# A change to a kernel

A Trainium2 kernel in Tile. Each change is traced through the code before it is run; then its result is given, and at the end why.

## The inputs

From the reference program:

~~~python
D_MODEL = 2048
BATCH = 1
SEQ = 256
DEPTH = 1
MIX_WIDTH = D_MODEL
ATTN_WIDTH = MIX_WIDTH // 2
CONV_WIDTH = MIX_WIDTH - ATTN_WIDTH
HEAD_DIM = 128
N_HEADS = ATTN_WIDTH // HEAD_DIM
CONV_GROUP = 128
N_CONV_GROUPS = CONV_WIDTH // CONV_GROUP
CONV_K = 3
IN_WIDTH = 3 * ATTN_WIDTH + 3 * CONV_WIDTH
MOBA_BLOCK = 256
MOBA_TOPK = 3
Q_CHUNK = 32
D_FF = 5632
FFN_CONV_K = 3
EPS = 1e-6
NEG_INF = -1e30
kernel_name = "hybrid_moba_shortconv_convffn_block"
_drawn_inputs = setup_inputs
def setup_inputs(seed: int = 0) -> dict:
    key = jax.random.key(seed)
    ks = jax.random.split(key, 20)
    f32 = jnp.float32
    nrm = lambda k, shape, s: jax.random.normal(k, shape, f32) * s
    gain = lambda k, shape: 1.0 + 0.02 * jax.random.normal(k, shape, f32)
    return {
        "x": jax.random.normal(ks[0], (BATCH, SEQ, D_MODEL), f32),
        "c": jax.random.normal(ks[1], (BATCH, D_MODEL), f32),
        "w_ada": nrm(ks[2], (DEPTH, D_MODEL, 6 * D_MODEL), 0.5 * D_MODEL ** -0.5),
        "b_ada": nrm(ks[3], (DEPTH, 6 * D_MODEL), 0.02),
        "norm1_g": gain(ks[4], (DEPTH, D_MODEL)),
        "w_in": nrm(ks[5], (DEPTH, D_MODEL, IN_WIDTH), D_MODEL ** -0.5),
        "q_norm_g": gain(ks[6], (DEPTH, HEAD_DIM)),
        "k_norm_g": gain(ks[7], (DEPTH, HEAD_DIM)),
        "conv_w": nrm(ks[8], (DEPTH, CONV_K, CONV_WIDTH), CONV_K ** -0.5),
        "conv_b": nrm(ks[9], (DEPTH, CONV_WIDTH), 0.02),
        "attn_out_g": gain(ks[10], (DEPTH, ATTN_WIDTH)),
        "conv_out_g": gain(ks[11], (DEPTH, CONV_WIDTH)),
        "w_out": nrm(ks[12], (DEPTH, MIX_WIDTH, D_MODEL), MIX_WIDTH ** -0.5),
        "norm2_g": gain(ks[13], (DEPTH, D_MODEL)),
        "w_ffn_up": nrm(ks[14], (DEPTH, D_MODEL, 2 * D_FF), D_MODEL ** -0.5),
        "ffn_conv_w": nrm(ks[15], (DEPTH, FFN_CONV_K, 2 * D_FF), FFN_CONV_K ** -0.5),
        "ffn_conv_b": nrm(ks[16], (DEPTH, 2 * D_FF), 0.02),
        "w_ffn_down": nrm(ks[17], (DEPTH, D_FF, D_MODEL), D_FF ** -0.5),
    }
def setup_inputs(seed=0):
    import zlib
    import numpy as np
    out = dict(_drawn_inputs(seed))
    spreads = {}
    factors = {'norm1_g': 7.366,
     'q_norm_g': 8.0,
     'k_norm_g': 8.0,
     'conv_b': 8.0,
     'attn_out_g': 8.0,
     'conv_out_g': 8.0,
     'norm2_g': 8.0,
     'ffn_conv_b': 8.0}
    for name, (base, spread) in spreads.items():
        noise = np.random.default_rng([zlib.crc32(name.encode()), seed]).standard_normal(out[name].shape)
        drawn = base * np.exp(spread * noise) if base else spread * noise
        out[name] = __import__('jax').numpy.asarray(drawn.astype(out[name].dtype))
    for name, factor in factors.items():
        out[name] = (out[name] * factor).astype(out[name].dtype)
    return out
~~~

## The kernel

This version passes the check below. Parts that the changes do not touch are left out, as marked.

~~~python
from contextlib import ExitStack
import concourse.bass as bass
import concourse.tile as tile
from concourse import mybir
from concourse.masks import make_identity
from concourse._compat import with_exitstack
F32 = mybir.dt.float32
F32R = mybir.dt.float32r
AF = mybir.ActivationFunctionType
ALU = mybir.AluOpType
AX = mybir.AxisListType
P = 128
D = 2048
S = 256
NK = D // P
ATT = 1024
HD = 128
NH = 8
DFF = 5632
EPS = 1e-6
# ... lines 21 to 39 stand in the diff
 'hold': [2, 0, 1],
 'evac': [1, 1, 0],
 'sq': [1, 2, 0],
 'tr': [2, 8, 4],
 'part': 0,
 'up': [[1, 3], [0, 3], [0, 3], [1, 2]],
 'gate': [-22, -11, -6, -3],
 'cls': {'att_n': 1,
         'qk_norm': 2,
         'out_norm': 0,
         'cols': 2,
# ... lines 51 to 54 left out
         'spread': 1,
         'conv_m': 2,
         'ffn_cols': 1,
         'h_chunks': 1,
# ... lines 59 to 68 left out
         'evac': 2,
         'qk_stat': 0,
         'load_x': 0,
         'att_t': 0,
         'att_o': 1,
         'gate_down': -1,
         'conv_g': 1,
         'conv_c': 0,
         'evac_in': -1,
# ... lines 78 to 84 stand in the diff
def tile_block(
    ctx: ExitStack,
    tc: tile.TileContext,
    x, c, w_ada, b_ada, norm1_g, w_in, q_norm_g, k_norm_g, conv_w, conv_b,
    attn_out_g, conv_out_g, w_out, norm2_g, w_up, fcw, fcb, w_down, out,
):
    nc = tc.nc
    mm = nc.tensor.matmul
    act = nc.scalar.activation
    V = nc.vector
    const = ctx.enter_context(tc.tile_pool(name="const", bufs=1))
    sb = ctx.enter_context(tc.tile_pool(name="sb", bufs=1))
    ps = ctx.enter_context(tc.tile_pool(name="ps", bufs=1, space=bass.MemoryType.PSUM))
    ctx.enter_context(tc.manual_schedule())
    def bank(name):
        return ps.tile([P, 512], F32, tag="b", bufs=8, name=name)
    def t2k(name, dt=F32):
        return sb.tile([P, 512], dt, tag="t2k", bufs=N_T2K, name=name)
    def t1k(name, dt=F32):
# ... lines 104 to 110 stand in the diff
        at = 0
        for src, r in srcs:
            nc.scalar.dma_start(t[at:at + r, :], src.rearrange("(r p) -> r p", p=P))
            at += r
        return t, n
    vc, _ = rows("vc", [(c[0], 16)])
    ident = const.tile([P, P], F32, name="ident")
    make_identity(nc, ident)
    ones = const.tile([P, P], F32, name="ones")
    nc.vector.memset(ones, 1.0)
    c32 = const.tile([P, P], F32, name="c32")
    nc.vector.memset(c32, 1.0 / 32.0)
    mask = const.tile([P, 384], F32, name="mask")
# ... lines 124 to 128 left out
    def to_cols(v, n, name):
        p = bank("pv_" + name)
        nc.tensor.transpose(p[:, :n], v[:n, :], ident[:n, :n])
        t = const.tile([P, n], F32, name=name)
        V.tensor_copy(t, p[:, :n])
        return t
    def rsqrt_a(ss, n, scale):
        m, t = small(n, "rsm"), small(n, "rst")
        V.tensor_scalar(m, ss, scale, EPS, op0=ALU.mult, op1=ALU.add)
        act(t, m, AF.Sqrt)
        return m, t
    def rsqrt_b(r, m, t):
        V.reciprocal(out=r, in_=t)
        V.scalar_tensor_tensor(out=t, in0=r, scalar=-0.5, in1=r, op0=ALU.mult, op1=ALU.mult)
        V.tensor_tensor(out=t, in0=t, in1=m, op=ALU.mult)
        V.scalar_tensor_tensor(out=r, in0=t, scalar=1.5, in1=r, op0=ALU.add, op1=ALU.mult)
# ... lines 145 to 149 left out
    def load_next():
        if pending:
            t = sb.tile([P, 4, 512], F32, tag="raw", bufs=N_RAW, name="raw")
            pending.pop(0)(t)
            ready.append(t)
    def take():
        t = ready.pop(0)
        return t
    def w_load(w, k0, nk, cols):
        def issue(t):
            if len(cols) == 1:
                a, n = cols[0]
                nc.sync.dma_start(
                    t[:, :nk, :n], w[0, k0 * P:(k0 + nk) * P, a:a + n].rearrange("(k p) f -> p k f", p=P))
            else:
                at = 0
                for a, n in cols:
                    nc.sync.dma_start(
                        t[:, :nk, at:at + n],
                        w[0, k0 * P:(k0 + nk) * P, a:a + n].rearrange("(k p) f -> p k f", p=P))
                    at += n
        return issue
    splits, halfway = [], []
    def split_hi(nk):
        t = take()
        hi = sb.tile([P, 4, 512], F32R, tag="hi", bufs=N_HL, name="hi")
        act(hi[:, :nk], t[:, :nk], AF.Copy)
        halfway.append((t, hi, nk))
    def split_lo():
        t, hi, nk = halfway.pop(0)
        lo = sb.tile([P, 4, 512], F32R, tag="lo", bufs=N_HL, name="lo")
        V.tensor_tensor(out=lo[:, :nk], in0=t[:, :nk], in1=hi[:, :nk].bitcast(F32), op=ALU.subtract)
        splits.append((hi, lo))
        load_next()
    csil = const.tile([P, NK], F32, name="csil")
    crep = const.tile([P, NK, 32], F32, name="crep")
    A1 = const.tile([P, NK], F32, name="A1")
    B1 = const.tile([P, NK], F32, name="B1")
# ... lines 188 to 195 stand in the diff
            self.acc = None
        def want(self, r):
            a = self.part * D + self.c0 * P
            k0 = r * self.rows
            def issue(t):
                nc.sync.dma_start(self.view(t), w_ada[0, k0 * P:(k0 + self.rows) * P, a:a + self.n]
                                  .rearrange("(k p) f -> p k f", p=P))
            return issue
        def view(self, t):
            return t.rearrange("p a b -> p (a b)").rearrange("p (k f) -> p k f", f=self.n)
# ... lines 206 to 232 stand in the diff
        def evac(self):
            if self.pe:
                ev = t2k(f"adae{self.part}_{self.c0}")[:, :self.n]
# ... lines 236 to 258 stand in the diff
                V.tensor_tensor(out=(B1 if self.part == SH1 else B2)[:, s], in0=z, in1=b, op=ALU.add)
            else:
                A, g = (A1, g1n) if self.part == SC1 else (A2, g2n)
# ... lines 262 to 271 stand in the diff
        tasks.setdefault(i, []).append((CFG["cls"].get(f.__name__, 0), f, a))
    done = set()
    hT = {}
    pacc = {}
    mainp = {}
    QK = ["q0", "k0", "v0", "q1", "k1", "v1"]
    CV = ["c0", "x0", "g0", "c1", "x1", "g1"]
# ... lines 279 to 285 stand in the diff
        if first:
            mainp[key] = [bank(f"m{key}{t}") for t in range(2)]
        order = [(k, t) for t in range(2) for k in range(nk)] if by_t else [(k, t) for k in range(nk) for t in range(2)]
        for k, t in order:
            o = mainp[key][t]
            a, b = (v[:, t * P:(t + 1) * P] for v in kts[k])
            mm(o, a, hi[:, k], start=(first and k == 0), stop=False)
            mm(o, a, lo[:, k], start=False, stop=False)
            mm(o, b, hi[:, k], start=False, stop=(last and k == nk - 1))
    def evac_in(f, si):
        for t in range(2):
            p = mainp[f, si][t]
            if si == len(SLICES) - 1:
                done.add(f)
            if si == 0:
                pacc[f, t] = t2k(f"pa_{f}{t}")
                act(pacc[f, t], p, AF.Copy)
# ... lines 303 to 316 stand in the diff
    N_IN = len(slots)
    mixT = {}
    x1, x1T = {}, {}
    ss2 = const.tile([P, 4, 2], F32, name="ss2")
# ... lines 321 to 329 stand in the diff
            y = t2k(f"y{f}{t}")
            V.scalar_tensor_tensor(out=y, in0=mainp["A", f][t], scalar=rAC["A"][:, t:t + 1], in1=gB[G1, f],
                                   op0=ALU.mult, op1=ALU.mult)
            V.tensor_tensor(out=x1[t, f], in0=y, in1=x1[t, f], op=ALU.add)
    def evac_c(f):
        assert "ea" in done and "part" in done
        done.add(f"ev{f}")
        for t in range(2):
            y = t2k(f"z{f}{t}")
            V.scalar_tensor_tensor(out=y, in0=mainp["C", f][t], scalar=rAC["C"][:, t:t + 1], in1=gB[G1, f],
                                   op0=ALU.mult, op1=ALU.mult)
            V.tensor_tensor(out=x1[t, f], in0=y, in1=x1[t, f], op=ALU.add)
    ya = {}
    def hold_a(f):
        for t in range(2):
            ya[t, f] = t2k(f"y{f}{t}")
            act(ya[t, f], mainp["A", f][t], AF.Copy, scale=rAC["A"][:, t:t + 1])
    def evac_out(f):
        done.add(f"ev{f}")
        for t in range(2):
            y = ya[t, f]
            V.scalar_tensor_tensor(out=y, in0=mainp["C", f][t], scalar=rAC["C"][:, t:t + 1], in1=y,
                                   op0=ALU.mult, op1=ALU.add)
            V.tensor_tensor(out=y, in0=y, in1=gB[G1, f], op=ALU.mult)
            V.tensor_tensor(out=x1[t, f], in0=y, in1=x1[t, f], op=ALU.add)
    def sq_out(f):
        assert f"ev{f}" in done
        done.add(f"sq{f}")
        for t in range(2):
            act(t2k("x1s"), x1[t, f], AF.Square, accum_out=ss2[:, f, t:t + 1])
    def tr_out(f):
        assert f"ev{f}" in done
        done.add(f"tr{f}")
        for h in range(2):
            p = bank(f"x1t{f}{h}")
            for k in range(2):
                for t in range(2):
                    nc.tensor.transpose(p[:, k * 256 + t * P:k * 256 + (t + 1) * P],
                                        x1[t, f][:, (2 * h + k) * P:(2 * h + k + 1) * P], ident)
            x1T[f * 2 + h] = t2k(f"x1T{f}{h}")
            act(x1T[f * 2 + h], p, AF.Copy)
    def ss_part():
        assert {"sq0", "sq1", "sq2"} <= done
        done.add("part")
        V.tensor_reduce(out=ss2[:, 3], in_=ss2[:, :3].rearrange("p f t -> p t f"), axis=AX.X, op=ALU.add)
        V.tensor_scalar(ss2[:, 3], ss2[:, 3], 1.0 / D, EPS, op0=ALU.mult, op1=ALU.add)
        act(small(2, "pre"), ss2[:, 3], AF.Sqrt)
    seq = [(g, part, k) for part, k0 in (("A", 0), ("C", 8)) for k in (k0, k0 + 4) for g in (0, 1)]
    seq += [(g, part, k) for g in (2, 3) for part, k0 in (("A", 0), ("C", 8)) for k in (k0, k0 + 4)]
    for n, (f, part, k) in enumerate(seq):
        def go(hi, lo, part=part, f=f, k=k, tf=n == len(seq) - 1):
            mm_tok((part, f), hi, lo, [halves(mixT[k + j]) for j in range(4)], 4, k % 8 == 0, k % 8 == 4, tf)
        slots.append((w_load(w_out, k, 4, [(f * 512, 512)]), 4, go))
        i = len(slots)
        if f < 3 and k == 4:
            at(i + CFG["hold"][f], hold_a, f)
        elif f < 3 and k == 12:
            at(i + CFG["evac"][f], evac_out, f)
            at(i + CFG["sq"][f], sq_out, f)
            at(i + CFG["tr"][f], tr_out, f)
        elif f == 3 and k == 4:
            at(i, evac_a, f)
            at(i + CFG["part"], ss_part)
    N_OUT = len(slots)
# ... lines 394 to 400 stand in the diff
        V.scalar_tensor_tensor(out=m, in0=q, scalar=1.0 / D, in1=ss2[:, 3], op0=ALU.mult, op1=ALU.add)
        act(q, m, AF.Sqrt)
        rsqrt_b(r, m, q)
        d = t1k("n2d")
        for t in range(2):
            V.tensor_scalar(d[:, t * P:(t + 1) * P], ident, r[:, t:t + 1], None, op0=ALU.mult)
        p = bank("n2b")
        mm(p[:, :256], ones, d, start=True, stop=True)
        h2_chunks(range(16), p[:, :256])
    def h2_chunks(ks, rB):
        ts = {}
        for n in range(len(ks) + 1):
            if n < len(ks):
                k = ks[n]
                xt = x1T[k // 2][:, (k % 2) * 256:(k % 2) * 256 + 256]
                t = ts[k] = t1k("h2f")
                V.scalar_tensor_tensor(out=t, in0=xt, scalar=A2[:, k:k + 1], in1=rB, op0=ALU.mult, op1=ALU.mult)
                h2T[k] = t2k(f"h2_{k}", F32R)
                act(h2T[k][:, :256], t, AF.Identity, bias=B2[:, k:k + 1])
            if n:
                k = ks[n - 1]
# ... lines 422 to 427 left out
    def up_sum(grp):
        new = grp not in ub
        c = [t2k(f"ub{grp}") for _ in range(2)]
        for ft in range(4):
            act(c[ft // 2][:, (ft % 2) * 256:(ft % 2) * 256 + 256], zp[grp][ft][:, 256:], AF.Copy)
# ... lines 433 to 458 left out
    def up_gate(grp):
        g, u = uy.pop(grp)
        V.tensor_tensor(out=g, in0=g, in1=u, op=ALU.mult)
        hi, lo = t2k(f"gh{grp}", F32R), t2k(f"gl{grp}", F32R)
        act(hi, g, AF.Copy)
        V.tensor_tensor(out=lo, in0=g, in1=hi.bitcast(F32), op=ALU.subtract)
# ... lines 465 to 492 left out
    for seg, (ga, gb_) in enumerate(SEGS):
        for ks in ((0, 16),):
            for grp in range(ga, gb_):
                for k in range(ks[0], ks[1], 4):
                    def go(hi, lo, grp=grp, k=k, ks=ks):
                        if k == ks[0]:
                            zp[grp] = [bank(f"z{grp}_{ft}") for ft in range(4)]
                        order = [(j, ft) for ft in range(4) for j in range(4)]
                        if grp == 0:
                            order.sort()
                        for j, ft in order:
                            xt = h2T[k + j]
                            first, last = k + j == ks[0], k + j == ks[1] - 1
                            o = zp[grp][ft]
                            wh, wl = hi[:, j, ft * P:(ft + 1) * P], lo[:, j, ft * P:(ft + 1) * P]
                            if last:
                                mm(o[:, :256], wl, xt[:, :256], start=False, stop=False)
                            mm(o, wh, xt, start=first, stop=last)
                            if not last:
                                mm(o[:, :256], wl, xt[:, :256], start=False, stop=False)
                    slots.append((w_load(w_up, k, 4, [(grp * 256, 256), (DFF + grp * 256, 256)]), 4, go))
                at(len(slots), up_sum, grp)
                at(len(slots) + CFG["up"][seg][0], up_conv, grp)
                at(len(slots) + CFG["up"][seg][1], up_gate, grp)
        ka, kb = 2 * ga, 2 * gb_
        if seg == len(SEGS) - 1:
            for f in range(4):
                at(len(slots) + CFG["gate"][f], gate_down, f)
        if seg == 1:
            UP_3 = len(slots)
        cuts = {18: (4, 4, 4, 3, 3), 16: (4, 4, 4, 4), 14: (4, 4, 3, 3), 12: (4, 4, 4), 10: (4, 3, 3), 8: (3, 3, 2), 6: (2, 2, 2)}[kb - ka]
        parts = []
        for f in range(0, 4, 2):
            k = ka
# ... lines 527 to 529 left out
        for f, k, n in parts:
            def go(hi, lo, seg=seg, f=f, k=k, n=n, ka=ka, kb=kb):
                last = k + n == kb
                mm_tok(("D", seg, f), hi, lo, [gT[k + j] for j in range(n)], n, k == ka, last,
                       last and seg == len(SEGS) - 1)
# ... lines 535 to 551 stand in the diff
                k = ks[n]
                xt = xnT[k // 2][:, (k % 2) * 256:(k % 2) * 256 + 256]
                t = ts[k] = t1k("hf")
                if CFG["h_act"]:
                    act(t, xt, AF.Identity, scale=A1[:, k:k + 1], bias=B1[:, k:k + 1])
                else:
                    V.tensor_scalar(t, xt, A1[:, k:k + 1], B1[:, k:k + 1], op0=ALU.mult, op1=ALU.add)
                hT[k] = t2k(f"h{k}", F32R)
                act(hT[k][:, :256], t, AF.Copy)
# ... lines 561 to 568 stand in the diff
    def col(which, t, h):
        return (h // 4) * 16 + (0 if which == "q" else 8) + t * 4 + h % 4
    def qk_stat(f):
        which, half = f[0], int(f[1])
        done.add(f + "s")
        assert f in done
        for t in range(2):
            y = t2k("sqj")
            for j in range(4):
                i = col(which, t, 4 * half + j)
                act(y[:, j * P:(j + 1) * P], pacc[f, t][:, j * P:(j + 1) * P], AF.Square,
                    accum_out=ssq[:, i:i + 1])
# ... lines 581 to 583 left out
    def qk_root(half):
        assert f"q{half}s" in done and f"k{half}s" in done
        rs[half] = rsqrt_a(qk_rs(half)[0], 16, 1.0 / HD)
    def qk_norm(half):
        rsqrt_b(qk_rs(half)[1], *rs[half])
        done.add(f"qk{half}")
        for w in "qk":
            for t in range(2):
                i = col(w, t, 4 * half)
                p3 = pacc[f"{w}{half}", t].rearrange("p (h d) -> p h d", d=HD)
# ... lines 594 to 599 stand in the diff
        for i, w in enumerate("qk"):
            for t in range(2):
                nc.tensor.transpose(p[:, i * 256 + t * P:i * 256 + (t + 1) * P],
                                    pacc[f"{w}{h // 4}", t][:, (h % 4) * P:(h % 4 + 1) * P], ident)
        qT, kT = t1k("qT"), t1k("kT")
        act(qT, p[:, :256], AF.Copy, scale=gq)
        act(kT, p[:, 256:], AF.Copy, scale=gk)
        att[h] = [qT, kT]
    def att_s(h):
        qT, kT = att[h]
        p = bank(f"as{h}")
        mm(p[:, :128], qT[:, :128], kT[:, :128], start=True, stop=True)
        mm(p[:, 128:384], qT[:, 128:], kT, start=True, stop=True)
        s = t2k("s")[:, :384]
        V.tensor_tensor(out=s, in0=p[:, :384], in1=mask, op=ALU.add)
        m, z = small(2, "m"), small(2, "z")
        V.reduce_max(out=m[:, 0:1], in_=s[:, :128], axis=AX.X)
        V.reduce_max(out=m[:, 1:2], in_=s[:, 128:], axis=AX.X)
        V.tensor_scalar(m, m, -SCALE, None, op0=ALU.mult)
        act(s[:, :128], s[:, :128], AF.Exp, bias=m[:, 0:1], scale=SCALE, accum_out=z[:, 0:1])
        act(s[:, 128:], s[:, 128:], AF.Exp, bias=m[:, 1:2], scale=SCALE, accum_out=z[:, 1:2])
        att[h] = s, z
    def att_n(h):
        s, z = att[h]
        r = small(2, "r")
        V.reciprocal(out=r, in_=z)
        V.tensor_scalar(s[:, :128], s[:, :128], r[:, 0:1], None, op0=ALU.mult)
        V.tensor_scalar(s[:, 128:], s[:, 128:], r[:, 1:2], None, op0=ALU.mult)
        att[h] = s
    def att_p(h):
        s = att[h]
        p = bank(f"ap{h}")
        for j in range(3):
            nc.tensor.transpose(p[:, j * P:(j + 1) * P], s[:, j * P:(j + 1) * P], ident)
        pt = t2k("pt")[:, :384]
        act(pt, p[:, :384], AF.Copy)
        att[h] = pt
    def mix_tile(k, src, gcol):
        mixT[k] = t2k(f"mix{k}", F32R)
        q, y = t1k("sq"), t1k("my")
        act(y, src, AF.Copy, scale=gcol)
        act(mixT[k][:, :256], y, AF.Copy)
        act(q, src, AF.Square)
        V.tensor_tensor(out=mixT[k][:, 256:], in0=y, in1=mixT[k][:, :256].bitcast(F32), op=ALU.subtract)
        return q
    def att_o(h):
        assert f"v{h // 4}" in done
        pt = att[h]
        p = bank(f"ao{h}")
        v = [pacc[f"v{h // 4}", t][:, (h % 4) * P:(h % 4 + 1) * P] for t in range(2)]
# ... lines 650 to 665 stand in the diff
        rsqrt(r, s, 2, 1.0 / ATT)
        rAC[w] = r
# ... lines 668 to 681 stand in the diff
        done.add(f"p{half}")
        for t in range(2):
            a, b = pacc[f"c{half}", t], pacc[f"x{half}", t]
            V.tensor_tensor(out=a, in0=a, in1=b, op=ALU.mult)
    def tr_tok(f, h):
        p = bank(f"tr{f}{h}")
        for k in range(2):
            for t in range(2):
                nc.tensor.transpose(p[:, k * 256 + t * P:k * 256 + (t + 1) * P],
                                    pacc[f, t][:, (2 * h + k) * P:(2 * h + k + 1) * P], ident)
        return p
    def conv_c(half, h):
        assert f"p{half}" in done
        p = t2k("cp")
        act(p, tr_tok(f"c{half}", h), AF.Copy)
        for k in range(2):
# ... lines 698 to 700 left out
            act(y, s, AF.Identity, bias=cb[:, i:i + 1], scale=cw[2][:, i:i + 1])
            V.scalar_tensor_tensor(out=y[:, 1:], in0=s[:, :255], scalar=cw[1][:, i:i + 1], in1=y[:, 1:],
                                   op0=ALU.mult, op1=ALU.add)
            V.scalar_tensor_tensor(out=y[:, 2:], in0=s[:, :254], scalar=cw[0][:, i:i + 1], in1=y[:, 2:],
                                   op0=ALU.mult, op1=ALU.add)
            cv[i] = y
    def conv_g(half, h):
        assert f"g{half}" in done
        done.add(f"gm{half}{h}")
        p = tr_tok(f"g{half}", h)
        for k in range(2):
            y = cv[4 * half + 2 * h + k]
            V.tensor_tensor(out=y, in0=p[:, k * 256:(k + 1) * 256], in1=y, op=ALU.mult)
    def conv_m(half, h):
        assert f"gm{half}{h}" in done
        for k in range(2):
            i = 4 * half + 2 * h + k
# ... lines 718 to 735 stand in the diff
        at(max(xl, in_last[f"c{half}"]) + o[0], conv_p, half)
        at(xl + o[1], conv_c, half, 0)
        at(xl + o[2], conv_c, half, 1)
        at(gl + o[3], conv_g, half, 0)
        at(gl + o[4], conv_g, half, 1)
        at(gl + o[5], conv_m, half, 0)
        at(gl + o[6], conv_m, half, 1)
        at(gl + o[7], conv_q, half)
    at(CFG["norms"][1], out_norm, "C", ssC)
    at(CFG["x1"], load_x)
# ... lines 746 to 766 stand in the diff
    v1, n1 = rows("v1", [(norm1_g[0], 16), (norm2_g[0], 16), (conv_w[0, 0], 8), (conv_w[0, 1], 8),
                         (conv_w[0, 2], 8), (conv_b[0], 8), (attn_out_g[0], 8), (conv_out_g[0], 8),
# ... lines 769 to 782 stand in the diff
        for j in range(4):
            act(junk[j], xr[t][:, j * 512:(j + 1) * 512], AF.Square, accum_out=s[:, 4 * t + j:4 * t + j + 1])
    s2 = small(2, "n1t")
    V.tensor_reduce(out=s2, in_=s.rearrange("p (t j) -> p t j", t=2), axis=AX.X, op=ALU.add)
    r1 = small(2, "n1r")
# ... lines 788 to 814 stand in the diff
          enumerate((fcw[0, 0], fcw[0, 1], fcw[0, 2], fcb[0]))]
    fcols = []
    def ffn_cols():
        for k, v in enumerate(vf):
            fcols.append(to_cols(v, 88, f"fc{k}"))
    at(CFG["fcols"], ffn_cols)
    for i in range(len(slots)):
        more = i + LA < len(slots)
        hi_late = i == N_OUT or i in CFG["hi_late"]
        if more and not hi_late:
            split_hi(slots[i + LA][1])
        todo = sorted(tasks.pop(i, []), key=lambda e: e[0])
# ... lines 827 to 829 left out
        if more and hi_late:
            split_hi(slots[i + LA][1])
        if more:
            split_lo()
# ... lines 834 to 836 left out
        hi, lo = splits.pop(0)
        slots[i][2](hi, lo)
        for g, r in extra.get(i, []):
            g.consume(r)
    for i in sorted(tasks):
        for _, f, a in sorted(tasks[i], key=lambda e: e[0]):
            f(*a)
_INS = ['x', 'c', 'w_ada', 'b_ada', 'norm1_g', 'w_in', 'q_norm_g', 'k_norm_g', 'conv_w', 'conv_b',
# ... lines 845 to 847 left out
def kernel(**inputs):
# ... lines 849 to 855 left out
    for name in _INS:
        a = _np.ascontiguousarray(inputs[name])
        arrays[f"in_{name}_dram"] = a
        args.append(nc.dram_tensor(f"in_{name}_dram", a.shape, _mybir.dt.from_np(a.dtype), kind="ExternalInput").ap())
    for i, (shape, dtype) in enumerate(_OUTS):
        dt = _mybir.dt.from_np(_np.dtype(dtype))
        args.append(nc.dram_tensor(f"out_{i}_dram", shape, dt, kind="ExternalOutput").ap())
# ... lines 863 to 867 left out
~~~

## The check

Each version is built for the chip and then run in the instruction-level simulator with its race detector on. The run must end, and the outputs must be finite and agree with the reference within bounds. A version can fail by a data race, a semaphore race, a deadlock, NaN or inf, wrong values, a read of memory that it has not written, or a refusal by the build. The simulator fills memory that was never written with NaN and refuses most reads of bytes that still belong to an earlier tile. Tile gives a tile its slot at its first write; tiles of one tag take their slots in the order in which the code first writes them, while other ready work may be reordered; a deadlock over slots is found when the kernel is built. The race detector takes semaphore waits and drains, with what follows from them, as order. Queue order serves between TensorE's matmuls and transposes, except in the row-tile case below; on another engine it does not order a compute instruction's write after an earlier compute instruction's read, whatever the distance. It also counts as data races, when nothing orders them, two engines on one PSUM bank and 32-partition quadrant, reads included; two matmuls from different row tiles of one tiling mode into one bank and quadrant; and two Pool instructions in which different Q7 cores both read or both write the same 16 partitions, the cores being counted from each operand's start partition. A wait on an engine's compute instruction covers its earlier compute instructions. Most reads of SBUF or PSUM bytes last written under another tensor's name are refused, padding included.

## Change 1, to the kernel above

~~~diff
--- before.py
+++ after.py
@@ -21,19 +21,19 @@
 SCALE = HD ** -0.5
 NEG = -1e30
 SH1, SC1, G1, SH2, SC2, G2 = range(6)
-CFG = {'ada': [[0, 8, False, 10, 14], [0, 4, False, 3, 7], [1, 4, False, 0, 7], [1, 12, True, 23, 4],
-         [4, 0, True, 13, 15], [4, 4, True, 52, 3], [0, 12, False, 25, 9], [2, 0, True, 40, 4],
-         [3, 0, True, 44, 0], [3, 8, True, 31, 3], [4, 8, True, 56, 6], [1, 8, False, 14, 9],
-         [3, 4, True, 39, 3], [2, 12, False, 48, 4], [4, 12, False, 55, 6], [2, 8, True, 46, 2],
-         [2, 4, True, 48, 4], [5, 12, True, 116, 9], [5, 8, False, 110, 10], [5, 4, False, 102, 8],
-         [5, 0, False, 89, 15], [3, 12, True, 35, 5]],
- 'bufs': [47, 10, 5, 3],
+CFG = {'ada': [[1, 2, 256, True, 0, 2], [0, 2, 256, True, 2, 2], [1, 4, 512, False, 3, 6], [0, 4, 512, True, 4, 6],
+         [1, 8, 1024, False, 9, 11], [0, 8, 512, True, 11, 6], [0, 12, 512, True, 14, 6],
+         [2, 0, 1024, False, 22, 14], [2, 8, 1024, False, 30, 18], [4, 0, 512, False, 37, 10], [4, 4, 512, False, 40, 10],
+         [3, 0, 512, False, 46, 10], [3, 4, 512, False, 48, 10], [4, 8, 512, True, 46, 6], [4, 12, 512, True, 50, 6], [3, 8, 512, True, 52, 6],
+         [3, 12, 512, True, 54, 6], [5, 0, 1024, False, 90, 16], [5, 8, 1024, False, 100, 16]],
+ 'bufs': [35, 10, 5, 3, 6],
  'order': ['k0', 'q0', 'k1', 'q1', 'v1', 'v0', 'c0', 'x0', 'g0', 'c1', 'x1', 'g1'],
+ 'pairs': ['k', 'q', 'v', 'c', 'x', 'g'],
  'segs': [8, 5, 5, 4],
- 'heads': [41, 42, 41, 43, 42, 44, 46, 46],
+ 'heads': [36, 37, 38, 39, 40, 41, 42, 43],
  'head_steps': [1, 1, 2, 3, 4],
  'conv': [[1, 2, 2, 3, 3, 3, 4, 6], [0, 1, 3, 3, 2, 3, 3, 4]],
- 'qk': [[1, 2], [1, 1]],
+ 'qk': [[1, 1], [1, 1]],
  'norms': [51, 55],
  'x1': 44,
  'fcols': 12,
@@ -78,7 +78,8 @@
          'qk_root': 0,
          'evac_out': 0},
  'la': 2,
- 'h_act': False,
+ 'h_act': True,
+ 'h_lag': 1,
  'hi_late': [2, 3, 7, 9, 14, 16, 22, 35, 36, 39, 45, 55, 58, 74, 79, 84, 85, 86, 89, 92, 106, 109, 113, 120,
              121, 137, 139, 145, 148, 149, 155, 165, 169, 187, 188, 199]}
 @with_exitstack
@@ -104,7 +105,9 @@
         return sb.tile([P, 256], dt, tag="t1k", bufs=N_T1K, name=name)
     def small(n, name):
         return sb.tile([P, n], F32, tag="small", bufs=16, name=name, padded_shape=[P, 32])
-    N_T2K, N_T1K, N_RAW, N_HL = CFG["bufs"]
+    def t4k(name):
+        return sb.tile([P, 1024], F32, tag="t4k", bufs=N_T4K, name=name)
+    N_T2K, N_T1K, N_RAW, N_HL, N_T4K = CFG["bufs"]
     def rows(name, srcs):
         n = sum(r for _, r in srcs)
         t = const.tile([n, P], F32, name=name)
@@ -188,8 +191,8 @@
     A2 = const.tile([P, NK], F32, name="A2")
     B2 = const.tile([P, NK], F32, name="B2")
     class Ada:
-        def __init__(self, part, c0, pe, n=512):
-            self.part, self.c0, self.pe, self.n = part, c0, pe, n
+        def __init__(self, part, c0, n, pe):
+            self.part, self.c0, self.n, self.pe = part, c0, n, pe
             self.rows = 2048 // n
             self.tiles = NK // self.rows
             self.nch = n // P
@@ -206,27 +209,27 @@
         def consume(self, r):
             t = self.view(take())
             if r == self.tiles - 1 and self.gate():
-                self.bias = t2k(f"gb{self.part}_{self.c0}")
                 a = self.part * D + self.c0 * P
-                nc.sync.dma_start(self.bias[0:1, :], b_ada[0:1, a:a + self.n])
-            if self.pe:
-                if r == 0:
-                    self.acc = bank(f"ada{self.part}_{self.c0}")[:, :self.n]
-                for j in range(self.rows):
+                self.bias = []
+                for i in range(0, self.n, 512):
+                    b = t2k(f"gb{self.part}_{self.c0}")
+                    nc.sync.dma_start(b[0:1, :], b_ada[0:1, a + i:a + i + 512])
+                    self.bias.append(b)
+            if r == 0:
+                what = f"ada{self.part}_{self.c0}"
+                self.acc = (bank(what) if self.pe else t4k(what) if self.n > 512 else t2k(what))[:, :self.n]
+            for j in range(self.rows):
+                i = self.rows * r + j
+                if self.pe:
                     q = 32 * (j % 4)
-                    mm(self.acc[q:q + 32, :], crep[:, self.rows * r + j, :], t[:, j, :],
+                    mm(self.acc[q:q + 32, :], crep[:, i, :], t[:, j, :],
                        start=(r == 0 and j < 4), stop=(r == self.tiles - 1 and j >= self.rows - 4),
                        tile_position=(0, q))
-            else:
-                if r == 0:
-                    self.acc = t2k(f"ada{self.part}_{self.c0}")[:, :self.n]
-                for j in range(self.rows):
-                    i = self.rows * r + j
-                    if i == 0:
-                        V.tensor_scalar(self.acc, t[:, j, :], csil[:, i:i + 1], None, op0=ALU.mult)
-                    else:
-                        V.scalar_tensor_tensor(out=self.acc, in0=t[:, j, :], scalar=csil[:, i:i + 1],
-                                               in1=self.acc, op0=ALU.mult, op1=ALU.add)
+                elif i == 0:
+                    V.tensor_scalar(self.acc, t[:, j, :], csil[:, i:i + 1], None, op0=ALU.mult)
+                else:
+                    V.scalar_tensor_tensor(out=self.acc, in0=t[:, j, :], scalar=csil[:, i:i + 1],
+                                           in1=self.acc, op0=ALU.mult, op1=ALU.add)
             load_next()
         def gate(self):
             return self.part in (G1, G2)
@@ -236,23 +239,27 @@
                 act(ev, self.acc, AF.Copy)
                 self.acc = ev
             if self.gate():
-                a, r = self.acc[0:1, :], self.bias[0:1, :]
-                V.scalar_tensor_tensor(out=a, in0=r, scalar=32.0 if self.pe else 1.0, in1=a,
-                                       op0=ALU.mult, op1=ALU.add)
+                for i, b in enumerate(self.bias):
+                    a = self.acc[0:1, i * 512:(i + 1) * 512]
+                    V.scalar_tensor_tensor(out=a, in0=b[0:1, :], scalar=32.0 if self.pe else 1.0, in1=a,
+                                           op0=ALU.mult, op1=ALU.add)
         def cols(self):
             m = self.nch
-            p = bank(f"adac{self.part}_{self.c0}")
-            for k in range(m):
-                nc.tensor.transpose(p[:, k * P:(k + 1) * P], self.acc[:, k * P:(k + 1) * P], ident)
-            z = small(4, "adaz")[:, :m]
-            if self.pe:
-                V.tensor_reduce(out=z, in_=p[:, :self.n].rearrange("p (k j r) -> p k j r", j=4, r=32)[:, :, :, 0],
-                                axis=AX.X, op=ALU.add)
-            else:
-                for k in range(m):
-                    act(self.acc[:, k * P:(k + 1) * P], p[:, k * P:(k + 1) * P], AF.Copy,
-                        accum_out=z[:, k:k + 1])
-            done.add((self.part, self.c0))
+            z = small(8, "adaz")[:, :m]
+            for h in range(0, m, 4):
+                n = min(4, m - h)
+                p = bank(f"adac{self.part}_{self.c0}")
+                for k in range(n):
+                    nc.tensor.transpose(p[:, k * P:(k + 1) * P], self.acc[:, (h + k) * P:(h + k + 1) * P], ident)
+                if self.pe:
+                    V.tensor_reduce(out=z[:, h:h + n],
+                                    in_=p[:, :n * P].rearrange("p (k j r) -> p k j r", j=4, r=32)[:, :, :, 0],
+                                    axis=AX.X, op=ALU.add)
+                else:
+                    for k in range(n):
+                        act(self.acc[:, (h + k) * P:(h + k + 1) * P], p[:, k * P:(k + 1) * P], AF.Copy,
+                            accum_out=z[:, h + k:h + k + 1])
+            done.update((self.part, self.c0 + k) for k in range(m))
             b = bcol[:, self.part * NK + self.c0:self.part * NK + self.c0 + m]
             s = slice(self.c0, self.c0 + m)
             if self.part in (SH1, SH2):
@@ -262,10 +269,12 @@
                 V.scalar_tensor_tensor(out=z, in0=z, scalar=1.0, in1=b, op0=ALU.add, op1=ALU.add)
                 V.tensor_tensor(out=A[:, s], in0=z, in1=g[:, s], op=ALU.mult)
         def spread(self):
-            p = bank(f"adab{self.part}_{self.c0}")
-            mm(p, c32 if self.pe else ones, self.acc, start=True, stop=True)
-            act(self.acc, p, AF.Copy)
-            gB[self.part, self.c0 // 4] = self.acc
+            for i in range(0, self.n, 512):
+                p = bank(f"adab{self.part}_{self.c0}")
+                a = self.acc[:, i:i + 512]
+                mm(p, c32 if self.pe else ones, a, start=True, stop=True)
+                act(a, p, AF.Copy)
+                gB[self.part, self.c0 // 4 + i // 512] = a
     gB = {}
     slots, tasks, extra = [], {}, {}
     def at(i, f, *a):
@@ -279,7 +288,7 @@
     COL = {"q0": 0, "q1": 1, "k0": 2, "k1": 3, "v0": 4, "v1": 5, "g0": 6, "g1": 7, "c0": 8, "c1": 9,
            "x0": 10, "x1": 11}
     ORDER = CFG["order"]
-    SLICES = [(0, 4), (4, 8), (8, 12), (12, 16)]
+    SLICES = [(0, 2), (2, 4), (4, 8), (8, 16)]
     def halves(v):
         return v[:, :256], v[:, 256:]
     def mm_tok(key, hi, lo, kts, nk, first, last, by_t=False):
@@ -303,14 +312,29 @@
             else:
                 V.tensor_tensor(out=pacc[f, t], in0=p, in1=pacc[f, t], op=ALU.add)
     in_last = {}
+    def pair_load(k, f):
+        def issue(t):
+            nc.sync.dma_start(t.rearrange("p (k h) f -> p k (h f)", k=2),
+                              w_in[0, k * P:(k + 2) * P, COL[f] * 512:COL[f] * 512 + 1024]
+                              .rearrange("(k p) f -> p k f", p=P))
+        return issue
     for si, (ka, kb) in enumerate(SLICES):
+        if kb - ka == 2:
+            for w in CFG["pairs"]:
+                def go(hi, lo, w=w, si=si, ka=ka):
+                    for h in range(2):
+                        mm_tok((f"{w}{h}", si), hi[:, h::2], lo[:, h::2], [halves(hT[ka + j]) for j in range(2)], 2,
+                               True, True)
+                slots.append((pair_load(ka, w + "0"), 4, go))
+                for h in range(2):
+                    at(len(slots), evac_in, f"{w}{h}", si)
+            continue
         for f in ORDER:
-            n = 4 if kb - ka == 4 else 3
-            for k in range(ka, kb, n):
-                first, last = k == ka, k + n == kb
-                def go(hi, lo, f=f, si=si, k=k, n=n, first=first, last=last):
-                    mm_tok((f, si), hi, lo, [halves(hT[k + j]) for j in range(n)], n, first, last)
-                slots.append((w_load(w_in, k, n, [(COL[f] * 512, 512)]), n, go))
+            for k in range(ka, kb, 4):
+                first, last = k == ka, k + 4 == kb
+                def go(hi, lo, f=f, si=si, k=k, first=first, last=last):
+                    mm_tok((f, si), hi, lo, [halves(hT[k + j]) for j in range(4)], 4, first, last)
+                slots.append((w_load(w_in, k, 4, [(COL[f] * 512, 512)]), 4, go))
             at(len(slots), evac_in, f, si)
             if si == len(SLICES) - 1:
                 in_last[f] = len(slots)
@@ -321,9 +345,10 @@
     rAC = {}
     def load_x():
         for t in range(2):
-            for f in range(4):
-                x1[t, f] = t2k(f"x1_{t}{f}")
-                nc.sync.dma_start(x1[t, f], x[0, t * P:(t + 1) * P, f * 512:(f + 1) * 512])
+            for f in range(0, 4, 2):
+                v = t4k(f"x1_{t}{f}")
+                nc.sync.dma_start(v, x[0, t * P:(t + 1) * P, f * 512:(f + 2) * 512])
+                x1[t, f], x1[t, f + 1] = v[:, :512], v[:, 512:]
     def evac_a(f):
         done.add("ea")
         for t in range(2):
@@ -394,7 +419,7 @@
     h2T, gT, zp = {}, {}, {}
     def norm2():
         assert {"tr0", "tr1", "tr2", "tr3"} <= done
-        assert all((part, c) in done for part in (SC2, SH2) for c in (0, 4, 8, 12))
+        assert all((part, c) in done for part in (SC2, SH2) for c in range(16))
         m, q, r = small(2, "n2m"), small(2, "n2q"), small(2, "n2r")
         for t in range(2):
             act(t2k("x1s"), x1[t, 3], AF.Square, accum_out=q[:, t:t + 1])
@@ -535,17 +560,17 @@
             slots.append((w_load(w_down, k, n, [(f * 512, 512)]), n, go))
             if k + n == kb:
                 at(len(slots), evac_down, seg, f)
+    ready_at = {}
     def spread_loads(g, a, span):
         for r in range(g.tiles):
             s = a + r * span // g.tiles
             extra.setdefault(s, []).append((g, r))
         at(s + 1, g.evac)
-        at(s + 2, g.spread if g.part in (G1, G2) else g.cols)
-        if g.part == SH1:
-            at(s + 3, h_chunks, range(g.c0, g.c0 + g.nch))
-    ada_init = [Ada(SC1, 0, True), Ada(SH1, 0, True)]
+        at(s + 2, g.spread if g.gate() else g.cols)
+        ready_at.update({(g.part, g.c0 + k): s + 2 for k in range(g.nch)})
+    ada_init = [Ada(SC1, 0, 256, True), Ada(SH1, 0, 256, True)]
     def h_chunks(ks):
-        assert (SC1, ks[0]) in done and (SH1, ks[0]) in done
+        assert all((part, k) in done for k in ks for part in (SC1, SH1))
         ts = {}
         for n in range(len(ks) + 1):
             if n < len(ks):
@@ -561,8 +586,13 @@
             if n:
                 k = ks[n - 1]
                 V.tensor_tensor(out=hT[k][:, 256:], in0=ts[k], in1=hT[k][:, :256].bitcast(F32), op=ALU.subtract)
-    for part, c0, pe, a, span in CFG["ada"]:
-        spread_loads(Ada(part, c0, pe), a, span)
+    for part, c0, n, pe, a, span in CFG["ada"]:
+        spread_loads(Ada(part, c0, n, pe), a, span)
+    by_slot = {}
+    for k in range(2, NK):
+        by_slot.setdefault(max(ready_at[SC1, k], ready_at[SH1, k]) + CFG["h_lag"], []).append(k)
+    for i, ks in by_slot.items():
+        at(i, h_chunks, ks)
     ssq = const.tile([P, 32], F32, name="ssq")
     rqk = const.tile([P, 32], F32, name="rqk")
     ssA = const.tile([P, 2], F32, name="ssA")
@@ -594,6 +624,7 @@
                 V.tensor_tensor(out=p3, in0=p3, in1=rqk[:, i:i + 4].unsqueeze(2).to_broadcast([P, 4, HD]),
                                 op=ALU.mult)
     att = {}
+    ssC = const.tile([P, 2], F32, name="ssC")
     def att_t(h):
         assert f"qk{h // 4}" in done
         p = bank(f"at{h}")
@@ -650,16 +681,22 @@
         mm(p[:, :256], v[0], pt[:, :256], start=True, stop=False)
         mm(p[:, 128:256], v[1], pt[:, 256:], start=False, stop=True)
         att[h] = (p, mix_tile(h, p[:, :256], gA[:, h:h + 1]))
+    sums = {}
+    def add_square(w, q, first, last):
+        if first:
+            sums[w] = q
+            return
+        V.tensor_tensor(out=sums[w], in0=sums[w], in1=q, op=ALU.add)
+        if last:
+            p = bank("ss" + w)
+            for t in range(2):
+                mm(p[:, t:t + 1], sums[w][:, t * P:(t + 1) * P], ones[:, 0:1], start=True, stop=True)
+            V.tensor_copy(ssA if w == "A" else ssC, p[:, :2])
     def att_q(h):
-        p, q = att.pop(h)
+        _, q = att.pop(h)
         done.add(f"ss{h}")
-        for t in range(2):
-            mm(p[:, 256 + t:257 + t], q[:, t * P:(t + 1) * P], ones[:, 0:1], start=True, stop=True)
-        assert h == 0 or "ss0" in done
-        if h == 0:
-            V.tensor_copy(ssA, p[:, 256:258])
-        else:
-            V.tensor_tensor(out=ssA, in0=p[:, 256:258], in1=ssA, op=ALU.add)
+        add_square("A", q, len([1 for g in range(8) if f"ss{g}" in done]) == 1,
+                   all(f"ss{g}" in done for g in range(8)))
     def out_norm(w, s):
         assert all(f"ss{h}" in done for h in range(8)) if w == "A" else {"cq0", "cq1"} <= done
         r = const.tile([P, 2], F32, name="r" + w)
@@ -668,14 +705,14 @@
     for half in range(2):
         for w in "qk":
             at(in_last[f"{w}{half}"], qk_stat, f"{w}{half}")
-        at(in_last[f"k{half}"] + CFG["qk"][half][0], qk_root, half)
-        at(in_last[f"k{half}"] + CFG["qk"][half][1], qk_norm, half)
+        i = max(in_last[f"{w}{half}"] for w in "qk")
+        at(i + CFG["qk"][half][0], qk_root, half)
+        at(i + CFG["qk"][half][1], qk_norm, half)
         for j in range(4):
             h = 4 * half + j
             for i, f in zip([0] + CFG["head_steps"], (att_t, att_s, att_n, att_p, att_o, att_q)):
                 at(CFG["heads"][h] + i, f, h)
     at(CFG["norms"][0], out_norm, "A", ssA)
-    ssC = const.tile([P, 2], F32, name="ssC")
     cv, cq = {}, {}
     def conv_p(half):
         assert f"c{half}" in done and f"x{half}" in done
@@ -718,18 +755,8 @@
             cq[i] = mix_tile(8 + i, cv.pop(i), gC[:, i:i + 1])
     def conv_q(half):
         done.add(f"cq{half}")
-        assert "cq0" in done
-        p = bank(f"cq{half}")
         for j in range(4):
-            q = cq.pop(4 * half + j)
-            for t in range(2):
-                mm(p[:, t * 4 + j:t * 4 + j + 1], q[:, t * P:(t + 1) * P], ones[:, 0:1], start=True, stop=True)
-        r = small(2, "cqs")
-        V.tensor_reduce(out=r, in_=p[:, :8].rearrange("p (t j) -> p t j", t=2), axis=AX.X, op=ALU.add)
-        if half == 0:
-            V.tensor_copy(ssC, r)
-        else:
-            V.tensor_tensor(out=ssC, in0=r, in1=ssC, op=ALU.add)
+            add_square("C", cq.pop(4 * half + j), half == 0 and j == 0, half == 1 and j == 3)
     for half in range(2):
         xl, gl = in_last[f"x{half}"], in_last[f"g{half}"]
         o = CFG["conv"][half]
@@ -746,21 +773,19 @@
     LA = CFG["la"]
     consume = []
     steps = [("a", g, r) for g in ada_init for r in range(g.tiles)]
-    consume += steps[:-1] + [("w", 0), steps[-1], ("w", 1)]
+    consume += steps[:2] + [("w", 0)] + steps[2:] + [("w", 1)]
     for i in range(len(slots)):
         if i + LA < len(slots):
             consume.append(("w", i + LA))
         consume += [("a", g, r) for g, r in extra.get(i, [])]
     for e in consume:
         want(slots[e[1]][0] if e[0] == "w" else e[1].want(e[2]))
-    load_next()
-    load_next()
     xr = []
     for t in range(2):
         r = sb.tile([P, 4, 512], F32, tag="hi", bufs=N_HL, name="xr").rearrange("p a b -> p (a b)")
         nc.sync.dma_start(r, x[0, t * P:(t + 1) * P, :])
         xr.append(r)
-    for _ in range(N_RAW - 2):
+    for _ in range(N_RAW):
         load_next()
     ccol = to_cols(vc, 16, "ccol")
     act(csil, ccol, AF.Silu)
@@ -769,14 +794,6 @@
                          (q_norm_g[0], 1), (k_norm_g[0], 1)])
     v2, n2 = rows("v2", [(b_ada[0], 96)])
     V.tensor_copy(crep, csil.unsqueeze(2).to_broadcast([P, NK, 32]))
-    for _, g, r in steps[:4]:
-        g.consume(r)
-    v1c = to_cols(v1, n1, "v1c")
-    bcol = to_cols(v2, n2, "bcol")
-    g1n, g2n = v1c[:, 0:16], v1c[:, 16:32]
-    cw = [v1c[:, 32 + 8 * k:40 + 8 * k] for k in range(3)]
-    cb, gA, gC = v1c[:, 56:64], v1c[:, 64:72], v1c[:, 72:80]
-    gq, gk = v1c[:, 80:81], v1c[:, 81:82]
     s = small(8, "n1s")
     junk = [t2k("j1") for _ in range(4)]
     for t in range(2):
@@ -788,27 +805,36 @@
     rsqrt(r1, s2, 2, 1.0 / D)
     for t in range(2):
         V.tensor_scalar(xr[t], xr[t], r1[:, t:t + 1], None, op0=ALU.mult)
-    for _, g, r in steps[4:6]:
+    for _, g, r in steps[:2]:
         g.consume(r)
+    v1c = to_cols(v1, n1, "v1c")
+    bcol = to_cols(v2, n2, "bcol")
+    g1n, g2n = v1c[:, 0:16], v1c[:, 16:32]
+    cw = [v1c[:, 32 + 8 * k:40 + 8 * k] for k in range(3)]
+    cb, gA, gC = v1c[:, 56:64], v1c[:, 64:72], v1c[:, 72:80]
+    gq, gk = v1c[:, 80:81], v1c[:, 81:82]
     xnT = {}
-    for j in range(8):
-        p = bank(f"xn{j}")
-        for k in range(2):
-            for t in range(2):
-                nc.tensor.transpose(p[:, k * 256 + t * P:k * 256 + (t + 1) * P],
-                                    xr[t][:, (2 * j + k) * P:(2 * j + k + 1) * P], ident)
-        xnT[j] = t2k(f"xnT{j}")
-        act(xnT[j], p, AF.Copy)
-    for _, g, r in steps[6:-1]:
+    def xn_cols(js):
+        for j in js:
+            p = bank(f"xn{j}")
+            for k in range(2):
+                for t in range(2):
+                    nc.tensor.transpose(p[:, k * 256 + t * P:k * 256 + (t + 1) * P],
+                                        xr[t][:, (2 * j + k) * P:(2 * j + k + 1) * P], ident)
+            xnT[j] = t2k(f"xnT{j}")
+            act(xnT[j], p, AF.Copy)
+    xn_cols([0])
+    ada_init[0].evac()
+    split_hi(slots[0][1])
+    xn_cols([1, 2])
+    ada_init[0].cols()
+    split_lo()
+    for _, g, r in steps[2:]:
         g.consume(r)
-    split_hi(slots[0][1])
-    split_lo()
-    steps[-1][1].consume(steps[-1][2])
-    for g in ada_init:
-        g.evac()
-    for g in ada_init:
-        g.cols()
-    h_chunks(range(4))
+    ada_init[1].evac()
+    ada_init[1].cols()
+    h_chunks(range(2))
+    xn_cols(range(3, 8))
     split_hi(slots[1][1])
     split_lo()
     vf = [rows(f"vf{k}", [(src, 88)])[0] for k, src in
~~~

### Trace

1. Hunks in order.
 - CFG: new `ada` rows of (part, c0, n, pe, start, span); `bufs` [47,10,5,3] becomes [35,10,5,3,6]; new `pairs`, `heads`, `qk`, `h_act`, `h_lag`.
 - `t4k`: new tag of [P,1024], 6 slots.
 - `Ada`: widths 256, 512 and 1024; `consume`, `evac`, `cols` and `spread` work in pieces of 512 columns; the bias is a list of t2k tiles.
 - `SLICES`: (0,2),(2,4),(4,8),(8,16); pair slots hold two column groups and four PSUM banks.
 - `load_x`: four t4k tiles in place of eight t2k.
 - `norm2` and `h_chunks` asserts per chunk; `ready_at` and `by_slot` place `h_chunks`.
 - `add_square`: sums squares in t1k tiles, one matmul pair at the end; `ssC` moves up.
 - Prologue: raw order, `xn_cols`, and the places of `evac`, `cols` and the splits change.

2. SBUF total. t2k loses 12 x 2048 = 24576 bytes per partition; t4k takes 6 x 4096 = 24576. The sum is unchanged, and `small(8)` stays inside its 128-byte padding.

3. Raw stream. Each initial Ada has n=256: rows 8, tiles 2, so `steps` has four entries. The load list is a,a,w0,a,a,w1. The code takes `steps[:2]`, `split_hi(slots[0])`, `steps[2:]`, `split_hi(slots[1])`, the same order. In tag "hi" the two `xr` tiles and the first split fill 3 slots; the second split follows `xn_cols(range(3, 8))`, the last reader of `xr`. `bcol` and `g1n` are set before the first `cols()`.

4. Pair layout. `"p (k h) f -> p k (h f)"` puts row block k, half h at index 2k+h. `hi[:, h::2]` has [P,2,512] and picks index 2k+h. COL of q0/q1, k0/k1, v0/v1, g0/g1, c0/c1 and x0/x1 are adjacent, so 1024 columns are the right ones.

5. Banks. A pair slot holds 4 banks until the next slot's `evac_in` (class -1, first). At slot 4 the Ada banks are at most two: 6 of 8. The PE `consume` writes four column tiles at partitions q, one row tile, so the quadrants are disjoint.

6. Ada arithmetic. For n=256, `start` covers j<4 of r=0, once per quadrant; `stop` is at r=1, j>=4. For `cols` with m=8 there are two banks, and z[:, h:h+n] covers 0:4 and 4:8. Parts 0, 1, 3 and 4 each cover chunks 0 to 15; parts 2 and 5 give gB indices 0 to 3. Every matmul output is at most 512 fp32 columns, one PSUM bank, as the Trainium skill's PSUM page requires.

7. `add_square`. Does a sum kept alive overfill t1k (10)? At slot 43: sum A 1, qT/kT of head 7 2, `att_o` 2, and 4 more if `cv` is in t1k (its line is left out): 9. At slot 46: sum A 1, `cv` 2, q 1, `cq` 2, new q and y 2: 8. It fits. Two `start=True` matmuls on separate columns accumulate nothing afterwards, and clearing bits leaves the data.

8. t4k. [1,8] is freed by slot 20. Gate part 2 takes 2 (slots 22 and 30), `load_x` at 44 takes 4: 6 of 6. Part 5 starts at 90, after the out projection (slots 48 to 63) releases part 2. It fits exactly.

9. Slots. Slice 0 uses 0-5, slice 1 uses 6-11, slice 2 uses 12-23, slice 3 uses 24-47. `h_chunks`: k=2,3 ready at 5, run at 6; k=4..7 ready at max(9,10), run at 11; k=8..11 ready at max(20,17) and k=12..15 at max(20,20), so all eight run at slot 21. All stand before their readers' slots.

10. Do 35 t2k slots hold this? Slice 0 makes every `pacc`: 12 groups x 2 = 24, living on past slot 21. After the prologue xnT[1..7] remain.
 - Slot 6: pacc 24, xnT 7, old hT 2 and the accumulator of [1,4,512,False] 1: 34. The old hT readers were issued in slot 5.
 - Slot 11: pacc 24, xnT[2..7] 6, hT[2,3] 2 = 32. The last read of xnT[2] is `act(t, xt, ...)` for k=5, before hT[5] is written. Peak 34.

11. Slot 21, by hand. Before it: pacc 24, xnT[4..7] 4, hT[4..7] 4 = 32. The hT[4..7] tiles are needed by every slice-2 slot through 23. Evacuated Ada tiles went with `cols` at 17 and 20.
 - hT[8]: 33. t for k=9 frees xnT[4]: 32. hT[9]: 33.
 - hT[10]: 34. xnT[5] freed: 33. hT[11]: 34.
 - hT[12]: 35. xnT[6] freed: 34. hT[13]: 35.
 - hT[14]: a 36th tile. xnT[7] is freed only by t of k=15, issued after the write of hT[14].

12. Can a slot still come free? The only other releases are hT[4..7], after the matmuls of slot 23. Those need `split_lo` for slot 23, issued at i=21 after the tasks. Slot 21 is not in `hi_late`, so its `split_hi` precedes the tasks, but the lo subtraction on VectorE stands behind the subtractions for hT[14] and hT[15], which wait on the blocked ScalarE write. If issue order is kept, the cycle closes: hT[14] waits on slot 23's matmuls, these on lo, lo on hT[14]. The kernel enters `tc.manual_schedule()`, which suggests that issue order is kept. If ready work were moved ahead, lo and the slot 22-23 matmuls could run first and release the tiles; that is the doubt left.

13. Remaining places. qk roots run at 29 and 33, after both statistics; `att_t(0)` is at 36; `att_o(0)` at 39 follows v0 at 36; `out_norm` at 51 follows `att_q(7)` at 47, and at 55 follows `conv_q(1)` at 52. These asserts hold.

14. Forecast: data flow and values look sound. The fault met first should be the t2k pool at slot 21, 36 live tiles against 35 slots, reported as a slot deadlock at build. A pass would require the scheduler to move slot 23's lo split past the blocked `h_chunks`.

Verdict before the run: it deadlocks (chance of passing: 30 in 100).

### Result

The version deadlocked.

~~~text
DeadlockException: Deadlock detected!
Tile raw_1439 (needed by I-1440, InstDMACopy from kernel.py::165) is waiting for a slot of tag 'raw' (without tag= or offset=, a tile's tag is its name) of pool 'sb' (bufs=5); all of that tag's slots are held by raw_1256, raw_1286, raw_1292, raw_1300, raw_1336.
Tile h14_1428 (needed by I-1429, InstActivation from kernel.py::585) is waiting for a slot of tag 't2k' of pool 'sb' (bufs=35); all of that tag's slots are held by h10_1408, h11_1413, h12_1418, h13_1423, h4_904, h5_908, h6_913, h7_918, h8_1399, h9_1403, pa_c00_528, pa_c01_530, pa_c10_532, pa_c11_534, pa_g00_639, pa_g01_641, pa_g10_643, pa_g11_645, pa_k00_355, pa_k01_357, pa_k10_359, pa_k11_361, pa_q00_405, pa_q01_407, pa_q10_409, pa_q11_411, pa_v00_460, pa_v01_462, pa_v10_464, pa_v11_466, pa_x00_585, pa_x01_587, pa_x10_589, pa_x11_591, xnT7_292.
If the tiles on a line above must be live at the same time, raise bufs= for their tag or give some of them another tag.
  line 889, in kernel: with _tile.TileContext(nc) as tc:
~~~

## Trying a fix

Steps 11 and 12 found it: h14_1428 is the 36th t2k tile, behind 24 pa_ tiles, h4 to h13 and xnT7_292; raw_1439 waits in turn. Heads 1 and 2 (slots 38, 39) and the first down segment may overfill the same 35 slots.

~~~diff
--- before.py
+++ after.py
@@ -30,6 +30,6 @@
  'order': ['k0', 'q0', 'k1', 'q1', 'v1', 'v0', 'c0', 'x0', 'g0', 'c1', 'x1', 'g1'],
  'pairs': ['k', 'q', 'v', 'c', 'x', 'g'],
- 'segs': [8, 5, 5, 4],
- 'heads': [36, 37, 38, 39, 40, 41, 42, 43],
+ 'segs': [7, 5, 5, 5],
+ 'heads': [36, 36, 37, 37, 40, 41, 42, 44],
  'head_steps': [1, 1, 2, 3, 4],
  'conv': [[1, 2, 2, 3, 3, 3, 4, 6], [0, 1, 3, 3, 2, 3, 3, 4]],
@@ -591,5 +591,8 @@
     by_slot = {}
     for k in range(2, NK):
-        by_slot.setdefault(max(ready_at[SC1, k], ready_at[SH1, k]) + CFG["h_lag"], []).append(k)
+        i = max(ready_at[SC1, k], ready_at[SH1, k]) + CFG["h_lag"]
+        if k >= 12:
+            i = max(i, in_last[ORDER[0]] - 2)
+        by_slot.setdefault(i, []).append(k)
     for i, ks in by_slot.items():
         at(i, h_chunks, ks)
~~~

Chunks 12 to 15 move to slot 24, after the last reads of hT[4..7] and before slot 25 needs them; slot 21 then peaks at 34. Heads 0 to 3 release four q0/k0 tiles at slot 37, before the pt tiles pile up; t1k should peak at 10. Seven groups leave 16 + 14 + 4 = 34 if `evac_down` keeps two t2k tiles per f. The doubt lies in left-out task classes and FFN lines, where 35 is likely reached exactly. Chance of passing: 64 in 100.

The patched version passed the check.

The run confirms that the version builds and passes in the simulator; the patched version was not run on a chip. The patch cures the fault, giving up the early making of chunks 12 to 15, the one-slot spacing of heads 0 to 3, the start of head 7 in slot 43 and the eight-group first segment. The `heads` and `segs` hunks were not tested alone. "Heads 1 and 2 (slots 38, 39)" overfilling hangs on left-out task classes; the segment claim guesses at `evac_down`.

## Why change 1 failed

The deciding rule is slot counting in issue order: a write that needs one tile more than its tag holds must wait for a release, and the build stops when every release that would serve depends, through data, slots or queue order, on that write. The build's message gives the shortage, and the code's order shows that the release stands behind the blocked write. Before the change, 47 `t2k` slots protected these lines, and each SH1 group made its four chunks in a call of its own.

On a chip. The build stops while the instructions are being ordered, so no program exists and nothing reaches a chip.

The trace in hindsight. Step 11 decided it, with step 12 closing the cycle, and the build refused the tile that it named. Two wordings are too broad. Step 9 says all `h_chunks` stand before their readers' slots, yet k=2,3 run in slot 6, the first slot that reads them, ahead of its matmuls. Step 1 says `consume` works in pieces of 512 columns, yet only its bias loads do; its accumulation covers all n columns. Neither bears on the verdict. Step 12's doubt, whether ready work could be moved past the blocked write, is settled: it was not moved, and the build stopped. Step 12 leaned on a guess there, what `tc.manual_schedule()` "suggests", and step 7 on the left-out line that allocates `cv`. The raw tiles in the message were not forecast but follow from step 12's cycle. The trace counted no `t2k` tiles past slot 21; the patched version keeps the 35 slots and also moves heads and FFN groups, whose need no run tested alone.

To carry over. When a change cuts a tag's slots or moves several producers into one scheduling slot, count the tag's live tiles at every write there, and where a write must wait, check that the release it needs does not depend on that write, by data, slots or queue order.
